# A change to a kernel

A Trainium2 kernel in raw Bass. Each change is traced through the code before it is run; then its result is given, and at the end why.

## The inputs

From the reference program:

~~~python
D_MODEL = 2048
BATCH = 1
SEQ = 512
DEPTH = 2
DEC_BATCH = 8
DEC_SEQ = 4
PAST_LEN = 2048
PAGE_SIZE = 128
N_META = 16
N_A_LAYERS = DEPTH // 2
N_B_LAYERS = DEPTH - N_A_LAYERS
GLA_HEADS = 4
GLA_KEY_DIM = D_MODEL // 2
GLA_VAL_DIM = D_MODEL
GLA_DK = GLA_KEY_DIM // GLA_HEADS
GLA_DV = GLA_VAL_DIM // GLA_HEADS
GATE_RANK = 16
GATE_LOGIT_NORM = 16.0
GLA_CHUNK = 64
GLA_IN_WIDTH = 2 * GLA_KEY_DIM + 2 * GLA_VAL_DIM + GATE_RANK
HEAD_DIM = 64
N_Q_HEADS = D_MODEL // HEAD_DIM
N_KV_HEADS = 8
GROUP = N_Q_HEADS // N_KV_HEADS
Q_WIDTH = N_Q_HEADS * HEAD_DIM
KV_WIDTH = N_KV_HEADS * HEAD_DIM
WINDOW = 128
BLOCK = 128
RMS_EPS = 1e-6
NEG_INF = -1e30
kernel_name = 'yoco_gla_swa_sink_step'
_drawn_inputs = setup_inputs
def setup_inputs(seed: int = 0) -> dict:
    key = jax.random.key(seed)
    ks = jax.random.split(key, 20)
    def nrm(k, shape, scale):
        return jax.random.normal(k, shape, jnp.float32) * scale
    win = min(WINDOW, PAST_LEN)
    return {
        'x_prompt': nrm(ks[0], (BATCH, SEQ, D_MODEL), 1.0),
        'x_sample': nrm(ks[1], (DEC_BATCH, DEC_SEQ, D_MODEL), 1.0),
        'state_gla': nrm(ks[2], (N_A_LAYERS, DEC_BATCH, GLA_HEADS, GLA_DK, GLA_DV), 1.0),
        'cache_k_win': nrm(ks[3], (DEC_BATCH, win, N_KV_HEADS, HEAD_DIM), 1.0),
        'cache_v_win': nrm(ks[4], (DEC_BATCH, win, N_KV_HEADS, HEAD_DIM), 1.0),
        'meta_tokens': nrm(ks[5], (N_META, D_MODEL), 1.0),
        'norm_a': 1.0 + nrm(ks[6], (N_A_LAYERS, D_MODEL), 0.02),
        'w_in_a': nrm(ks[7], (N_A_LAYERS, D_MODEL, GLA_IN_WIDTH), D_MODEL ** -0.5),
        'w_gk2_a': nrm(ks[8], (N_A_LAYERS, GATE_RANK, GLA_KEY_DIM), GATE_RANK ** -0.5),
        'b_gk2_a': nrm(ks[9], (N_A_LAYERS, GLA_KEY_DIM), 0.02),
        'onorm_a': 1.0 + nrm(ks[10], (N_A_LAYERS, GLA_DV), 0.02),
        'w_out_a': nrm(ks[11], (N_A_LAYERS, GLA_VAL_DIM, D_MODEL), GLA_VAL_DIM ** -0.5),
        'norm_kv': 1.0 + nrm(ks[12], (D_MODEL,), 0.02),
        'w_kv': nrm(ks[13], (D_MODEL, 2 * KV_WIDTH), D_MODEL ** -0.5),
        'norm_b': 1.0 + nrm(ks[14], (N_B_LAYERS, D_MODEL), 0.02),
        'w_in_b': nrm(ks[15], (N_B_LAYERS, D_MODEL, 2 * Q_WIDTH), D_MODEL ** -0.5),
        'sinks_b': nrm(ks[16], (N_B_LAYERS, N_Q_HEADS), 1.0),
        'w_out_b': nrm(ks[17], (N_B_LAYERS, Q_WIDTH, D_MODEL), Q_WIDTH ** -0.5),
        'norm_f': 1.0 + nrm(ks[18], (D_MODEL,), 0.02),
    }
def setup_inputs(seed=0):
    import zlib
    import numpy as np
    out = dict(_drawn_inputs(seed))
    spreads = {}
    factors = {'b_gk2_a': 6.489,
     'onorm_a': 5.239,
     'norm_kv': 2.926,
     'norm_b': 8.0,
     'sinks_b': 64.0,
     'norm_f': 8.055}
    for name, (base, spread) in spreads.items():
        noise = np.random.default_rng([zlib.crc32(name.encode()), seed]).standard_normal(out[name].shape)
        drawn = base * np.exp(spread * noise) if base else spread * noise
        out[name] = jnp.asarray(drawn.astype(out[name].dtype))
    for name, factor in factors.items():
        out[name] = (out[name] * factor).astype(out[name].dtype)
    return out
~~~

## The kernel

This version passes the check below. Parts that the changes do not touch are left out, as marked.

~~~python
import numpy as np
import concourse.bass as bass
from concourse import mybir
from contextlib import ExitStack
FP32 = mybir.dt.float32
FP16 = mybir.dt.float16
I32 = mybir.dt.int32
BF16 = mybir.dt.bfloat16
ALU = mybir.AluOpType
ACT = mybir.ActivationFunctionType
AX = mybir.AxisListType
P = 128
DM = 2048
NK = DM // P
SEQ, META, DB, DT = 512, 16, 8, 4
SMP = DB * DT
EXT = SMP + META
TOK = SEQ + EXT
HALF = TOK // 2
LIVE = SEQ + SMP
HALF_B = LIVE // 2
NT = SEQ // P
NB = NT + 1
HEADS, DK, DV = 4, 256, 512
KT, VT = DK // P, DV // P
RANK = 16
GN = 16.0
KV = 8
NORM_STEPS = 16
AR_WORDS = 22296
GRP = 4
HD = 64
EPS = 1e-6
# ... lines 34 to 50 left out
MAGIC = 0x5F3759DF
HI_EXP = 0x7F800000
X_MAX = 2.0 ** 10
W_MAX = 2.0 ** 15
def first(x):
    return isinstance(x, int) and x == 0
def head_unit_at(h, j):
    k = j - 2
    return U_HEAD * h + j, U_HEAD // 2 * h + j // 2, USES * h + k + 1 + (0 if k < 7 else 1 if k == 7 else 2)
# ... lines 60 to 65 left out
def consts_array():
    parts, where, at = [], {}, 0
# ... lines 68 to 103 left out
class Tally:
    def __init__(self, sem, base=0):
        self.sem, self.base, self.n = sem, base, 0
    def inc(self, ins):
        ins.then_inc(self.sem, 1)
        self.n += 1
    @property
    def value(self):
        return self.base + self.n
    def link(self, eng, ins):
        self.inc(ins)
        eng.wait_ge(self.sem, self.value)
def yoco_kernel(nc, I, OUTS):
    ctx = ExitStack()
    _, where = consts_array()
    with ctx:
        def sb(name, shape, dt=FP32):
            return ctx.enter_context(nc.sbuf_tensor(name, shape, dt))
        def sem(name):
            return ctx.enter_context(nc.semaphore(name))
        def sems(name, n):
            return [sem(f"{name}{k}") for k in range(n)]
        H = sb("H", [P, NK, TOK])
        O = sb("O", [P, NK, TOK])
        W = sb("W", [P, WR, NK, P])
        CST = sb("CST", [P, max(b for _, b in where.values())])
        ones = sb("ones", [P, P])
        RB = sb("RB", [P, TOK])
        GV = sb("GV", [P, 76])
        SK = sb("SK", [P, 4 * KV])
        SKR = sb("SKR", [P, KV])
        small = sb("small", [P, 72])
        wjunk = sb("wjunk", [P, DM], mybir.dt.bfloat16)[:]
# ... lines 137 to 139 left out
        undo = sb("undo", [P, 3, 4])
        GS = sb("GS", [P, 3])
        OS = sb("OS", [P, KV])
        out_fix = sb("out_fix", [P, 4])
        step = sb("step", [P, 3, 3])
# ... lines 145 to 147 left out
        ident = C("ident")
        G_A, G_KV, G_B, G_F, B_GK, G_O = 0, 16, 32, 48, 64, 72
        AR = sb("AR", [P, AR_WORDS])
        top = [0]
        def take(shape):
            n = int(np.prod(shape))
            v = AR[:, top[0]:top[0] + n]
            top[0] += n
            assert top[0] <= AR_WORDS, top
            if len(shape) == 2:
                v = v.rearrange("p (a b) -> p a b", a=shape[0])
            if len(shape) == 3:
                v = v.rearrange("p (a b c) -> p a b c", a=shape[0], b=shape[1])
            return v
# ... lines 162 to 168 stand in the diff
        sx = take([P])
        top[0] = 0
        Dd = take([2, KT * TOK])
        Dd = [Dd[:, n, :].rearrange("p (a b) -> p a b", a=KT) for n in range(2)]
        Tt = take([2, KT * TOK])
        Tt = [Tt[:, n, :].rearrange("p (a b) -> p a b", a=KT) for n in range(2)]
# ... lines 175 to 182 left out
        TH = take([2, TOK])
        att, attx = take([NT, P]), take([EXT])
        S = take([KT, DV])
# ... lines 186 to 191 stand in the diff
        glr = take([TOK])
        gk2 = take([DK])
        el = take([KT, NT + DB + 1])
# ... lines 195 to 202 left out
        to = take([4, TOK])
# ... lines 204 to 217 left out
        PP = [ctx.enter_context(nc.psum_tensor(f"PP{n}", [P, 2, 512], FP32)) for n in range(2)]
        BS = ctx.enter_context(nc.psum_tensor("BS", [P, 2, 512], FP32))
        B0, B1 = BS[:, 0, :], BS[:, 1, :]
        B2, B3 = [ctx.enter_context(nc.psum_tensor(f"B{n}", [P, 512], FP32)) for n in (2, 3)]
# ... lines 222 to 238 stand in the diff
        g_act, decay_exp = sem("g_act"), sem("decay_exp")
        d_ready, e_ready, t_ready = sem("d_ready"), sem("e_ready"), sem("t_ready")
        scores_done, scores_kept, attx_ready = sem("scores_done"), sem("scores_kept"), sem("attx_ready")
# ... lines 242 to 267 left out
        COLS = [slice(t * P, (t + 1) * P) for t in range(NT)] + [slice(SEQ, TOK)]
# ... lines 269 to 273 left out
        def PV(k, half=HALF):
# ... lines 275 to 277 left out
        def bank4(b, w=P):
            return b[:, 0:4 * w].rearrange("p (a n) -> p a n", a=4)
# ... lines 280 to 285 left out
        def over(ap, n, axis=1):
            shape = list(ap.shape)
# ... lines 288 to 292 left out
        def parts(buf, n):
            v = buf[:, n, :].bitcast(FP16)
            return v[:, 0:TOK], v[:, TOK:2 * TOK]
# ... lines 296 to 301 left out
        def alone(eng):
            eng.sem_inc(passed, 1)
        ss_c, ms_c, lg_c, rs_c, nt_c = (small[:, 40 + 5 * k:45 + 5 * k] for k in range(5))
        eps_c = small[:, 65:66]
# ... lines 306 to 325 stand in the diff
                elif not (isinstance(u, int) and u < 2):
# ... lines 327 to 338 stand in the diff
            w_out_a = I["w_out_a"][0].rearrange("(k p) n -> p k n", p=P)
            for n in range(NK):
                if n < 2:
                    sp.wait_ge(w_ready, 2 * (U_KV - 2 + n) + 2)
                elif n < 4:
                    sp.wait_ge(proj_done, NK + OUT_A - 3 + n)
                else:
                    sp.wait_ge(proj_done, NK + OUT_A + n - 3)
                sp.dma_start(W[:, n % WR, 0:K_A, :], w_out_a[:, 0:K_A, n * P:(n + 1) * P]).then_inc(w_in[n % WR], 16)
            for j in range(WR):
                sp.wait_ge(proj_done, NK + OUT_A + 12 + j + 1)
# ... lines 350 to 363 left out
        def _(pe):
            mm = nc.tensor.matmul
            def transpose(out, in_):
# ... lines 367 to 389 stand in the diff
                    pe.wait_ge(pp_free[j % 2], freed)
# ... lines 391 to 420 stand in the diff
                for k in range(*ks):
                    if k % (NK // 2) == 0:
                        pe.wait_ge(w_ready, 2 * u + 1 + 2 * k // NK)
                    if k == 0:
                        pe.wait_ge(pp_free[j % 2], 8 + half + use // 2)
# ... lines 426 to 428 left out
                    if fresh is not None:
                        pe.wait_ge(h_ready, fresh + k + 1)
# ... lines 431 to 541 left out
            def ext_base(i):
                pe.wait_ge(o_kept, 5 * i + 4)
                for v in range(VT):
                    last = mm(B0[:, v * EXT:(v + 1) * EXT], Vx[0:EXT, v * P:(v + 1) * P], attx[0:EXT, :],
                              start=(v == 0), stop=False, skip_group_check=True)
# ... lines 547 to 552 stand in the diff
                    pe.wait_ge(smp_new, 2 * DB * i + 2 * GRP)
                for j in range(GRP):
# ... lines 555 to 569 left out
            def seq_state(i, u):
# ... lines 571 to 576 left out
                for a, bank in enumerate((B2, B3)):
                    rows = slice(SMP * a, SMP * (a + 1))
                    last = mm(bank[:], kdm[rows, p, kt * P:(kt + 1) * P], Vs[rows, :], start=True, stop=True)
                last.then_inc(smp_u, 1)
            def out_early(a, b):
                for f in range(a, b):
# ... lines 583 to 591 left out
                    if k == K_A - 1:
                        last.then_inc(proj_done, 1)
            def head_step(i, h, more):
                rec, proj = i is not None, h is not None
                def piece(n, parts):
                    a, b = n * (NK // parts), (n + 1) * (NK // parts)
                    if proj:
                        head_unit(h, a // NK, (a % NK, (b - 1) % NK + 1), more)
                    else:
# ... lines 601 to 606 stand in the diff
                    elif rec:
                        kd_rows(i)
# ... lines 609 to 751 left out
            def group_step(i, g):
                att_, proj = i is not None, g is not None
# ... lines 754 to 802 left out
            for t in range(NT + 1):
                n = LIVE_WID[t]
                last = mm(B0[0:n, 2 * t:2 * t + 2], acc[:, LIVE_COLS[t]], ones[:, 0:2], start=True, stop=True)
            last.then_inc(ms_done, 1)
        @block.scalar
# ... lines 808 to 826 stand in the diff
                    act.wait_ge(block_summed, at[0] - 1)
                alone(act)
                x = W[:, j % 2].rearrange("p k n -> p (k n)")
                A(wjunk, x, ACT.Square, accum_out=WSUM[:, j % 2:j % 2 + 1]).then_inc(w_summed, 1)
            def unit_high(at, j):
                act.wait_ge(w_step, 6 * at[0] + 4)
                if not first(at[0]) and not (isinstance(at[0], int) and at[0] == 1):
                    act.wait_ge(proj_done, NK + at[2])
                for c in range(2):
                    ks = slice(c * NK // 2, (c + 1) * NK // 2)
                    A(w_parts(j % 2)[0][:, ks], W[:, j % 2, ks], ACT.Copy, scale=SCL[:, j % 4, 0:1]).then_inc(w_hi, 1)
            def prepare(at_fn, base, j, last=False):
                unit_high(at_fn(*base, j), j)
                if not last:
                    unit_sum(at_fn(*base, j + 1), j + 1)
            def prepare_high(at_fn, base, j):
                unit_high(at_fn(*base, j), j)
# ... lines 844 to 870 stand in the diff
                if after is not None:
                    act.wait_ge(*after)
                A(halves(o[:, 0:2 * cols]), PV(j, cols), ACT.Copy, scale=unscale(j))
                A(halves(th[:, j % 2, 0:2 * cols]), PV(j, cols), ACT.Tanh, scale=unscale(j, 2)).then_inc(pp_free[j % 2], 1)
# ... lines 875 to 938 left out
            def head_step(i, h, more):
                rec, proj = i is not None, h is not None
# ... lines 941 to 943 left out
                for n in range(8):
# ... lines 945 to 948 left out
                    if rec:
# ... lines 950 to 952 left out
                            end_decay(i)
                        elif n == 7:
# ... lines 955 to 962 stand in the diff
                    if proj and t % 2:
                        prepare_sum(head_unit_at, (h,), 6 + t // 2)
# ... lines 965 to 982 left out
                if proj:
                    prepare(head_unit_at, (h,), 11, last=not more)
                    q_tile(h, 0)
                    if more:
                        prepare(head_unit_at, (h,), 12)
                    q_tile(h, 1)
            head_step(None, 0, True)
            with act.Fori(0, HEADS - 2) as i:
                head_step(i, i + 1, True)
            head_step(HEADS - 2, HEADS - 1, False)
            head_step(HEADS - 1, None, False)
            def squares(half, base):
                with act.Fori(0, NK // 4) as i:
                    for j in range(4):
                        act.wait_ge(pp_free[j % 2], 8 + half + 2 * i + j // 2 + 1)
                        if j >= 2:
                            act.wait_ge(acc_done, base + 4 * i + j - 1)
                        A(sqa[:, j % 2, :], tile(H, 4 * i + j), ACT.Square).then_inc(sq_a, 1)
                    act.wait_ge(acc_done, base + 4 * i + 4)
# ... lines 1002 to 1063 left out
            def group_step(i, g):
                att_, proj = i is not None, g is not None
# ... lines 1066 to 1083 left out
                if att_:
# ... lines 1085 to 1087 left out
                    A(wjunk[:, 0:2 * LIVE].rearrange("p (a n) -> p a n", a=2), o, ACT.Square,
                      accum_out=OS[:, ds(i, 1)]).then_inc(o_summed, 1)
# ... lines 1090 to 1096 left out
            def out_tiles(i, more=True):
                for j in range(4):
# ... lines 1099 to 1105 left out
                    A(xg[:, j % 2, 0:LIVE], x2[:, j % 2, 0:LIVE], ACT.Copy,
                      scale=GV[:, ds(G_F + 4 * i + j, 1)]).then_inc(xg_ready, 1)
# ... lines 1108 to 1115 left out
            for t in (1, 3):
                act.wait_ge(n_dve, 7)
                A(YR[:, t, :], YR[:, t, :], ACT.Copy, scale=rs_c[:, t:t + 1]).then_inc(y_scaled, 1)
        @block.vector
        def _(dve):
            V = nc.vector
            TT, TS, STT = V.tensor_tensor, V.tensor_scalar, V.scalar_tensor_tensor
            V.memset(ones[:], 1.0)
            V.memset(eps_c, EPS)
            V.memset(small[:, 40:65], 1.0).then_inc(setup, 1)
            dve.wait_ge(setup, 1)
            def newton(y, x, tmp, tally):
                tally.link(dve, TT(tmp, y, y, ALU.mult))
# ... lines 1129 to 1146 stand in the diff
                tally.link(dve, TS(half.bitcast(I32), x.bitcast(I32), 1, None, ALU.logical_shift_right))
                tally.link(dve, TS(guess.bitcast(I32), half.bitcast(I32), -1, MAGIC, ALU.mult, ALU.add))
                tally.link(dve, TS(out.bitcast(I32), guess.bitcast(I32), HI_EXP, None, ALU.bitwise_and))
# ... lines 1150 to 1155 stand in the diff
            scale_of(GS[:], B3[:, 64:67], step[:, 0, :], step[:, 1, :], step[:, 2, :], X_MAX, gt)
            gt.link(dve, V.reciprocal(undo[:, :, 0], GS[:]))
            for k, f in ((1, 1.0), (2, 0.5), (3, 1 / 16)):
                gt.link(dve, TS(undo[:, :, k], undo[:, :, 0], f, None, ALU.mult))
# ... lines 1160 to 1169 stand in the diff
                dve.wait_ge(block_summed, u + 1)
                t = Tally(w_step, 6 * u)
                x, half, guess = (step[:, k, 0:1] for k in range(3))
                scale_of(SCL[:, j % 4, 0:1], total, x, half, guess, W_MAX, t)
                t.link(dve, V.reciprocal(x, SCL[:, j % 4, 0:1]))
                t.link(dve, TS(SCL[:, j % 4, 1:4], undo[:, norm, 1:4], x, None, ALU.mult))
            def unit_low(at, j, halves_=(0, 1)):
                for c in halves_:
                    ks = slice(c * NK // 2, (c + 1) * NK // 2)
                    high, low = w_parts(j % 2)
                    dve.wait_ge(w_hi, 2 * at[0] + c + 1)
                    STT(out=low[:, ks], in0=W[:, j % 2, ks], scalar=SCL[:, j % 4, 0:1], in1=high[:, ks], op0=ALU.mult,
                        op1=ALU.subtract).then_inc(w_ready, 1)
# ... lines 1183 to 1208 stand in the diff
                    op1=ALU.mult).then_inc(gate_done, 1)
            def head_gate(h, j):
                gate(tile(O, VT * h + j), TH, j, (pp_free[j % 2], 8 + 7 * h + j // 2 + 1))
            def head_v_keep(h, j):
                dve.wait_ge(vmain_done, 4 * h + j + 1)
                V.tensor_copy(Vn[:, :, j * P:(j + 1) * P], bank4(B1)).then_inc(vmain_kept, 1)
            def head_v_ext(h, j, after):
# ... lines 1216 to 1219 left out
                V.tensor_copy(Vx[0:EXT, j * P:(j + 1) * P], B1[0:EXT, 0:P]).then_inc(vn_kept, 1)
# ... lines 1221 to 1353 left out
            def head_step(i, h, more):
                rec, proj = i is not None, h is not None
                def prepare(j, part):
                    if part == 0:
                        unit_scale(head_unit_at(h, j), j, 0)
                    unit_low(head_unit_at(h, j), j, (part,))
# ... lines 1360 to 1370 left out
                for n in range(8):
                    if rec:
# ... lines 1373 to 1381 left out
                            end_qk(i)
                        elif n == 6:
                            take_scores(i, 7)
# ... lines 1385 to 1392 stand in the diff
                for t in range(NT):
                    if rec:
# ... lines 1395 to 1462 left out
            for j in range(8):
# ... lines 1464 to 1469 left out
                if j < 4:
# ... lines 1471 to 1473 left out
                    TS(halves(kdup[HD:P, 2 * j + 1, :]), PV(j)[HD:P], un, None, ALU.mult).then_inc(pp_free[j % 2], 1)
                elif j > 4:
                    v_keep(4 * HEADS, j - 5, Wn, Wx)
            dve.wait_ge(h_ready, 3 * NK)
# ... lines 1478 to 1484 stand in the diff
                    src = qB[a:a + HD, r // 2, SEQ:SEQ + SMP].rearrange("p (s t) -> p s t", t=DT)
                    V.tensor_copy(diag_view(Qz, DT * r, DT)[0:HD], src).then_inc(qz_ready, 1)
# ... lines 1487 to 1555 left out
            def group_step(i, g):
                att_, proj = i is not None, g is not None
# ... lines 1558 to 1569 left out
                for n in range(8):
# ... lines 1571 to 1578 left out
                    if proj:
                        at = group_unit_at(g, n // 2 + 1)
# ... lines 1581 to 1599 left out
            x, half, guess = (step[:, k, 0:1] for k in range(3))
# ... lines 1601 to 1635 left out
            for t in (0, 2, 4):
                n = LIVE_WID[t]
                TS(YR[0:n, t, :], YR[0:n, t, :], rs_c[0:n, t:t + 1], None, ALU.mult).then_inc(y_scaled_v, 1)
        @block.gpsimd
# ... lines 1640 to 1645 stand in the diff
                src = I["state_gla"][0, s].rearrange("h (k p) v -> h p k v", p=P)
                src = src[h] if isinstance(h, int) else src[ds(h, 1)].rearrange("h p k v -> (h p) k v")
                alone(pool)
                G.dma_start(S0[:, s % SR, :, :], src).then_inc(s0_in[s % SR], 16)
            def store_state(h, s):
                dst = OUTS[3][0, s].rearrange("h (k p) v -> h p k v", p=P)
# ... lines 1652 to 1665 stand in the diff
                                ALU.mult).then_inc(kdm_ready, 1)
            def head_step(i, more):
                if more:
                    pool.wait_ge(proj_done, NK + USES * i + 10)
                    alone(pool)
                    G.dma_start(gk2[0:RANK, :], gk[:, ds(DK * (i + 1), DK)]).then_inc(gk2_in, 16)
                pool.wait_ge(vn_kept, 4 * i + 4)
                for a in range(2):
                    alone(pool)
                    G.dma_start(Vs[SMP * a:SMP * (a + 1), :], Vx[0:SMP, :]).then_inc(vs_in, 16)
# ... lines 1676 to 1712 left out
            def residual(base, src, dst, half, cols):
# ... lines 1714 to 1717 left out
                def body(i, more):
                    for j in range(4):
                        n = 4 * i + j
                        pool.wait_ge(pp_free[j % 2], 8 + half + 2 * i + j // 2 + 1)
                        if more and src is not None:
                            s_ = src[ds(n + 4, 1)].rearrange("a p n -> (a p) n")
# ... lines 1724 to 1734 left out
                        G.tensor_tensor(acc[:, 0:cols], acc[:, 0:cols], sqa[:, j % 2, 0:cols], ALU.add).then_inc(acc_done, 1)
                    pool.wait_ge(acc_done, base + 4 * i + 4)
# ... lines 1737 to 1740 left out
            pool.wait_ge(rb_ready, 2)
            G.memset(acc[:], 0.0).then_inc(acc_zero, 1)
            pool.wait_ge(acc_zero, 2)
            w = OUTS[6], OUTS[7]
            for c_, name in enumerate(("cache_k_win", "cache_v_win")):
# ... lines 1746 to 1752 stand in the diff
                alone(pool)
                G.dma_start(w[1][s, P - DT:P].rearrange("t k d -> t (k d)"),
                            Wx[DT * s:DT * (s + 1), :]).then_inc(win_out, 16)
            pool.wait_ge(kw_kept, 2)
            G.dma_start(OUTS[4][0].rearrange("w k d -> w (k d)"), kwin).then_inc(win_out, 16)
# ... lines 1758 to 1816 left out
def kernel(**inputs):
# ... lines 1818 to 1821 left out
    for name in _INS:
        a = np.ascontiguousarray(inputs[name])
        arrays[f"in_{name}"] = a
        ins[name] = nc.dram_tensor(f"in_{name}", a.shape, mybir.dt.from_np(a.dtype), kind="ExternalInput").ap()
    table, _ = consts_array()
    arrays["in_consts"] = table
    ins["consts"] = nc.dram_tensor("in_consts", table.shape, FP32, kind="ExternalInput").ap()
# ... lines 1829 to 1832 left out
~~~

## The check

Each version is built for the chip and then run in the instruction-level simulator with its race detector on. The run must end, and the outputs must be finite and agree with the reference within bounds. A version can fail by a data race, a semaphore race, a deadlock, NaN or inf, wrong values, a read of memory that it has not written, or a refusal by the build. The simulator fills memory that was never written with NaN and refuses most reads of bytes that still belong to an earlier tile.

## Change 1, to the kernel above

~~~diff
--- before.py
+++ after.py
@@ -162,7 +162,6 @@
         XR = take([5, DM])
         junk = take([DM])
         tn = junk[:, 0:3 * TOK].rearrange("p (a b) -> p a b", a=3)
-        xt = take([2, TOK])
         NV = take([P])
         nv_sq = take([3 * NK])
         diag = take([5, P])
@@ -186,6 +185,9 @@
         S0 = take([SR, KT, DV])
         o_sb = take([2, VT * P])
         wglr = o_sb[:, 0, 0:NK * RANK].rearrange("p (a b) -> p a b", a=NK)
+        lr_sel = o_sb[:, 0, NK * RANK:NK * RANK + RANK]
+        lr_parts = o_sb[:, 1, 0:2 * NK * RANK].bitcast(FP16).rearrange("p (s a b) -> p s a b", s=2, a=NK)
+        lr_sum = Tt[0].rearrange("p k n -> p (k n)")[:, 0:TOK]
         sq = take([VT * P])
         rr, ra, rv = take([P]), take([P]), take([P])
         kdR = take([DK])
@@ -222,17 +224,20 @@
         x0T = nc.dram_tensor("x0T", (NK, P, TOK), FP32, kind="Internal").ap()
         x1T = nc.dram_tensor("x1T", (NK, P, TOK), FP32, kind="Internal").ap()
         cst_in, x_in, vec_in = sem("cst_in"), sems("x_in", 5), sem("vec_in")
+        id_in, xe_done, xe_kept = sem("id_in"), sem("xe_done"), sem("xe_kept")
+        lr_summed, lr_kept = sem("lr_summed"), sem("lr_kept")
         w_in, w_staged = sems("w_in", WR), sems("w_staged", 2)
         w_summed, block_summed, w_step = sem("w_summed"), sem("block_summed"), sem("w_step")
         w_hi, w_ready = sem("w_hi"), sem("w_ready")
         o_summed, os_ready, os_done, os_step = sem("o_summed"), sem("os_ready"), sem("os_done"), sem("os_step")
         gs_ready, gs_done, gs_step = sem("gs_ready"), sem("gs_done"), sem("gs_step")
+        t_even, t_odd = sem("t_even"), sem("t_odd")
         t_ready_x, x_hi, glr_step, gate_done = sem("t_ready_x"), sem("x_hi"), sem("glr_step"), sem("gate_done")
         wglr_in, gk2_in = sem("wglr_in"), sem("gk2_in")
         proj_done, pp_free = sem("proj_done"), sems("pp_free", 2)
         setup, sink_rows, passed, stage_step = sem("setup"), sem("sink_rows"), sem("passed"), sem("stage_step")
         vecs_done, vecs_kept = sem("vecs_done"), sem("vecs_kept")
-        row_ss, rs_act, rs_dve = sem("row_ss"), sem("rs_act"), sem("rs_dve")
+        row_ss, rs_dve = sem("row_ss"), sem("rs_dve")
         diag_ready, bc_done, rb_ready = sem("diag_ready"), sem("bc_done"), sem("rb_ready")
         h_ready, x0_out, glr_kept = sem("h_ready"), sems("x0_out", 2), sem("glr_kept")
         th_ready, vtr_done, vn_kept = sem("th_ready"), sem("vtr_done"), sem("vn_kept")
@@ -306,20 +311,12 @@
         block = ctx.enter_context(nc.Block())
         @block.sync
         def _(sp):
-            sp.dma_start(CST[:], I["consts"]).then_inc(cst_in, 16)
+            sp.dma_start(CST[:, 0:P], I["consts"][:, 0:P]).then_inc(id_in, 16)
+            sp.dma_start(XR[0:SMP, NT, :], I["x_sample"].rearrange("b t d -> (b t) d")).then_inc(x_in[NT], 16)
+            sp.dma_start(XR[SMP:EXT, NT, :], I["meta_tokens"]).then_inc(x_in[NT], 16)
             for t in range(NT):
                 sp.dma_start(XR[:, t, :], I["x_prompt"][0, t * P:(t + 1) * P, :]).then_inc(x_in[t], 16)
-            sp.dma_start(XR[0:SMP, NT, :], I["x_sample"].rearrange("b t d -> (b t) d")).then_inc(x_in[NT], 16)
-            sp.dma_start(XR[SMP:EXT, NT, :], I["meta_tokens"]).then_inc(x_in[NT], 16)
-            rows = ((G_A, "norm_a", NK), (G_B, "norm_b", NK), (B_GK, "b_gk2_a", KT * HEADS), (G_O, "onorm_a", VT))
-            for at, name, n in rows:
-                sp.dma_start(NV[at:at + n, :], I[name].rearrange("a (n p) -> (a n) p", p=P)).then_inc(vec_in, 16)
-            for at, name in ((G_KV, "norm_kv"), (G_F, "norm_f")):
-                sp.dma_start(NV[at:at + NK, :], I[name].rearrange("(n p) -> n p", p=P)).then_inc(vec_in, 16)
-            sp.dma_start(small[0:1, 0:32], I["sinks_b"]).then_inc(vec_in, 16)
-            sp.dma_start(small[0:KV, 32:36], I["sinks_b"].rearrange("a (g r) -> (a g) r", r=GRP)).then_inc(vec_in, 16)
             w_in_a = I["w_in_a"][0].rearrange("(k p) n -> p k n", p=P)
-            sp.dma_start(wglr, w_in_a[:, :, 6144:6144 + RANK]).then_inc(wglr_in, 16)
             def weights(u, j, src, col, whole=None):
                 if whole is not None:
                     sp.wait_ge(proj_done, NK + whole)
@@ -327,12 +324,18 @@
                     sp.wait_ge(w_ready, 2 * u - 2)
                 alone(sp)
                 sp.dma_start(W[:, j % 2, :, :], src[:, :, ds(col, P)]).then_inc(w_staged[j % 2], 16)
+            def tables():
+                rest = I["consts"].shape[1]
+                sp.dma_start(CST[:, P:rest], I["consts"][:, P:rest]).then_inc(cst_in, 16)
+                sp.dma_start(wglr, w_in_a[:, :, 6144:6144 + RANK]).then_inc(wglr_in, 16)
             def head_weights(h):
                 kinds = [4096 + h * DV, 4096 + h * DV + P, 4096 + h * DV + 2 * P, 4096 + h * DV + 3 * P,
                          2048 + h * DV, 2048 + h * DV + P, 2048 + h * DV + 2 * P, 2048 + h * DV + 3 * P,
                          1024 + h * DK, 1024 + h * DK + P, h * DK, h * DK + P]
                 for j, col in enumerate(kinds):
                     weights(head_unit_at(h, j)[0], j, w_in_a, col)
+                    if first(h) and j == 1:
+                        tables()
             head_weights(0)
             with sp.Fori(1, HEADS) as h:
                 head_weights(h)
@@ -367,23 +370,20 @@
                 k = in_.shape[0]
                 b = in_.start_partition() if callable(in_.start_partition) else in_.start_partition
                 return nc.tensor.transpose(out, in_, CST[b:b + k, b:b + k])
-            pe.wait_ge(cst_in, 16)
-            pe.wait_ge(vec_in, 128)
-            pe.wait_ge(setup, 1)
-            transpose(B2[:, 0:76], NV[0:76, :])
-            mm(B3[:, 0:32], ones[0:1, :], small[0:1, 0:32], start=True, stop=True)
-            pe.wait_ge(sink_rows, 1)
-            mm(B3[:, 32:40], sx[0:KV, :], ident[0:KV, 0:KV], start=True, stop=True).then_inc(vecs_done, 1)
-            def x_tile(n):
-                if n >= 2:
-                    pe.wait_ge(pp_free[n % 2], n // 2)
-                for t in range(NT):
-                    if n == 0:
-                        pe.wait_ge(x_in[t], 16)
-                    transpose(PP[n % 2][:, 0, COLS[t]], XR[:, t, n * P:(n + 1) * P])
-                if n == 0:
-                    pe.wait_ge(x_in[NT], 32)
-                transpose(PP[n % 2][:, 1, 0:EXT], XR[0:EXT, NT, n * P:(n + 1) * P]).then_inc(proj_done, 0 + 1)
+            pe.wait_ge(id_in, 16)
+            pe.wait_ge(x_in[NT], 32)
+            for n in range(NK):
+                last = transpose(BS[:, n // 8, (n % 8) * EXT:(n % 8 + 1) * EXT], XR[0:EXT, NT, n * P:(n + 1) * P])
+                if n % 8 == 7:
+                    last.then_inc(xe_done, 1)
+            def x_rows(t):
+                pe.wait_ge(x_in[t], 16)
+                for b in range(4):
+                    if t:
+                        pe.wait_ge(pp_free[b // 2], 2 * (t - 1) + 2 if t == NT - 1 else 2 * (t - 1) + b % 2 + 1)
+                    for n in range(4 * b, 4 * b + 4):
+                        last = transpose(PP[b // 2][:, b % 2, (n % 4) * P:(n % 4 + 1) * P], XR[:, t, n * P:(n + 1) * P])
+                    last.then_inc(proj_done, 1)
             def block_sum(u, j, out, freed=None):
                 pe.wait_ge(w_summed, u + 1)
                 if freed is not None:
@@ -391,30 +391,45 @@
                 alone(pe)
                 top_half = WSUM[:].bitcast(BF16)[:, 2 * (j % 2) + 1:2 * (j % 2) + 2]
                 mm(out, ones[:].bitcast(BF16)[:, 1:2 * P:2], top_half, start=True, stop=True).then_inc(block_summed, 1)
-            def low_rank(k):
-                pe.wait_ge(t_ready_x, k + 1)
-                for c, b in enumerate((B2, B3)):
-                    last = mm(b[0:RANK, 0:HALF], wglr[:, k, :], tn[:, k % 3, c * HALF:(c + 1) * HALF], start=(k == 0),
-                              stop=(k == NK - 1))
-                last.then_inc(glr_step, 1)
+            x_rows(0)
+            pe.wait_ge(vec_in, 128)
+            pe.wait_ge(setup, 1)
+            transpose(B2[:, 0:76], NV[0:76, :])
+            mm(B3[:, 0:32], ones[0:1, :], small[0:1, 0:32], start=True, stop=True)
+            x_rows(1)
+            pe.wait_ge(sink_rows, 1)
+            mm(B3[:, 32:40], sx[0:KV, :], ident[0:KV, 0:KV], start=True, stop=True).then_inc(vecs_done, 1)
+            x_rows(2)
             pe.wait_ge(vecs_kept, 2)
             pe.wait_ge(gs_ready, 2)
             mm(B3[:, 64:67], ones[:], GS[:], start=True, stop=True).then_inc(gs_done, 1)
-            x_tile(0)
-            x_tile(1)
+            x_rows(3)
+            block_sum(0, 0, B2[:, 0:1])
+            pe.wait_ge(xe_kept, 2)
             pe.wait_ge(diag_ready, 5)
             for t in range(NT):
                 mm(B0[:, COLS[t]], ones[:], diag[:, t, :], start=True, stop=True)
             mm(B1[:, 0:EXT], ones[0:EXT, :], diag[0:EXT, NT, 0:EXT], start=True, stop=True).then_inc(bc_done, 1)
-            pe.wait_ge(wglr_in, 16)
-            for n in range(2, NK):
-                x_tile(n)
-                low_rank(n - 2)
-                if n == 6:
-                    pe.wait_ge(rb_ready, 1)
-                    block_sum(0, 0, B0[:, 0:1])
-            low_rank(NK - 2)
-            low_rank(NK - 1)
+            def low_rank_total():
+                pe.wait_ge(lr_summed, 1)
+                pe.wait_ge(rb_ready, 1)
+                mm(B0[:, 0:1], ones[:], OS[:, 0:1], start=True, stop=True).then_inc(gs_done, 1)
+            def low_rank():
+                pe.wait_ge(gs_ready, 3)
+                wide = 2 * RANK
+                for r in range(NK // 4):
+                    for w, s_, x_, e in ((0, r == 0, 0, False), (0, False, 1, False), (1, False, 0, r == NK // 4 - 1)):
+                        for c, b in enumerate((B2, B3)):
+                            for q in range(4):
+                                k = 4 * r + q
+                                last = mm(b[wide * q:wide * (q + 1), 0:HALF], lr_parts[:, w, k, :],
+                                          parts(H, k)[x_][:, c * HALF:(c + 1) * HALF], start=s_, stop=e)
+                last.then_inc(glr_step, 1)
+            def low_rank_join():
+                pe.wait_ge(lr_kept, 3)
+                for c, b in enumerate((B0, B1)):
+                    last = mm(b[0:RANK, 0:HALF], lr_sel, lr_sum[:, c * HALF:(c + 1) * HALF], start=True, stop=True)
+                last.then_inc(glr_step, 1)
             def project(at, j, use, half, src, fresh=None, ks=(0, NK), after=None, cols=HALF):
                 u = at[0]
                 w_high, w_low = w_parts(j % 2)
@@ -547,6 +562,7 @@
                 last.then_inc(extbase, 1)
             def seq_read(i, g):
                 if g == 0:
+                    pe.wait_ge(cst_in, 16)
                     pe.wait_ge(qs_ready, i + 1)
                     pe.wait_ge(s_ready, 10 * i + 10)
                 else:
@@ -601,6 +617,8 @@
                         out_early(a, b)
                 for n in range(8):
                     piece(n, 2)
+                    if first(h) and n in (1, 5, 7):
+                        (low_rank_total, low_rank, low_rank_join)[n // 3]()
                     if rec and n < 7:
                         scores(i, n)
                         n == 6 and scores(i, 7)
@@ -808,19 +826,19 @@
         def _(act):
             A = nc.scalar.activation
             act.wait_ge(setup, 1)
-            for t in range(NT + 1):
+            for s, t in enumerate((NT, 0, 1, 2, 3)):
                 n = WID[t]
                 act.wait_ge(x_in[t], 16 if t < NT else 32)
-                if t:
-                    act.wait_ge(row_ss, t)
+                if s:
+                    act.wait_ge(row_ss, s)
                 A(junk[0:n, :], XR[0:n, t, :], ACT.Square, accum_out=ss_c[0:n, t:t + 1]).then_inc(row_ss, 1)
-            act.wait_ge(rs_dve, 1)
-            A(lg_c, ms_c, ACT.Ln).then_inc(rs_act, 1)
-            act.wait_ge(rs_act, 1)
-            A(rs_c, lg_c, ACT.Exp, scale=-0.5).then_inc(rs_act, 1)
-            act.wait_ge(vecs_done, 1)
-            A(SK[:], B3[:, 0:32], ACT.Copy, scale=-1.0).then_inc(vecs_kept, 1)
-            A(SKR[:], B3[:, 32:40], ACT.Copy, scale=-1.0).then_inc(vecs_kept, 1)
+                if s == 3:
+                    act.wait_ge(vecs_done, 1)
+                    A(SK[:], B3[:, 0:32], ACT.Copy, scale=-1.0).then_inc(vecs_kept, 1)
+                    A(SKR[:], B3[:, 32:40], ACT.Copy, scale=-1.0).then_inc(vecs_kept, 1)
+            for b in (2, 3):
+                act.wait_ge(proj_done, 4 * NT - 3 + b)
+                nc.scalar.copy(O[:, 4 * b:4 * b + 4, COLS[3]], bank4(PP[1][:, b % 2, :])).then_inc(pp_free[1], 1)
             def unit_sum(at, j):
                 act.wait_ge(w_staged[j % 2], 16 * (at[1] + 1))
                 if not (isinstance(at[0], int) and at[0] < 2):
@@ -844,27 +862,36 @@
             def prepare_sum(at_fn, base, j):
                 unit_sum(at_fn(*base, j), j)
             def x_high(buf, src, n, base, cols=TOK):
-                act.wait_ge(t_ready_x, base + n + 1)
+                act.wait_ge(t_ready_x, base - NK + n + 1)
                 A(parts(buf, n)[0][:, 0:cols], src, ACT.Copy).then_inc(x_hi, 1)
-            for n in range(NK + 1):
-                if n < NK:
-                    act.wait_ge(proj_done, n + 1)
-                    if n >= 2:
-                        act.wait_ge(t_ready_x, n - 1)
-                        act.wait_ge(x0_out[n % 2], 16 * (n // 2))
-                    nc.scalar.copy(xt[:, n % 2, 0:SEQ], PP[n % 2][:, 0, :])
-                    nc.scalar.copy(xt[:, n % 2, SEQ:TOK], PP[n % 2][:, 1, 0:EXT]).then_inc(pp_free[n % 2], 1)
-                if n:
-                    x_high(H, tn[:, (n - 1) % 3, :], n - 1, 0)
-                if n == 4:
-                    unit_sum(head_unit_at(0, 0), 0)
-                if n == 8:
-                    prepare(head_unit_at, (0,), 0)
-            act.wait_ge(glr_step, NK)
-            for b in range(2):
-                act.wait_ge(x0_out[b], 8 * NK)
-            A(glr[0:RANK, 0:HALF], B2[0:RANK, 0:HALF], ACT.Copy, scale=undo[0:RANK, 0, 1:2]).then_inc(g_act, 1)
-            A(glr[0:RANK, HALF:TOK], B3[0:RANK, 0:HALF], ACT.Copy, scale=undo[0:RANK, 0, 1:2]).then_inc(glr_kept, 1)
+            unit_sum(head_unit_at(0, 0), 0)
+            act.wait_ge(bc_done, 1)
+            nc.scalar.copy(RB[:, 0:SEQ], B0[:])
+            nc.scalar.copy(RB[:, SEQ:TOK], B1[:, 0:EXT]).then_inc(rb_ready, 1)
+            unit_high(head_unit_at(0, 0), 0)
+            for n in range(NK):
+                act.wait_ge((t_even, t_odd)[n % 2], n // 2 + 1)
+                A(parts(H, n)[0], tn[:, n % 3, :], ACT.Copy, scale=GV[:, G_A + n:G_A + n + 1]).then_inc(x_hi, 1)
+                if n == 1:
+                    unit_sum(head_unit_at(0, 1), 1)
+                if n == 10:
+                    unit_high(head_unit_at(0, 1), 1)
+            act.wait_ge(wglr_in, 16)
+            act.wait_ge(w_summed, 2)
+            A(wjunk[:, 0:NK * RANK].rearrange("p (a b) -> p a b", a=NK), wglr, ACT.Square, accum_out=OS[:, 0:1]).then_inc(lr_summed, 1)
+            act.wait_ge(lr_summed, 1)
+            act.wait_ge(x0_out[0], 16)
+            def low_rank_high():
+                act.wait_ge(gs_step, 15)
+                A(lr_parts[:, 0, :, 0:RANK], wglr, ACT.Copy, scale=out_fix[:, 0:1]).then_inc(lr_kept, 1)
+            def low_rank_keep():
+                act.wait_ge(glr_step, 1)
+                for c, b in enumerate((B2, B3)):
+                    nc.scalar.copy(lr_sum[:, c * HALF:(c + 1) * HALF], b[:, 0:HALF]).then_inc(lr_kept, 1)
+            def low_rank_out():
+                act.wait_ge(glr_step, 2)
+                A(glr[0:RANK, 0:HALF], B0[0:RANK, 0:HALF], ACT.Copy, scale=out_fix[0:RANK, 1:2]).then_inc(g_act, 1)
+                A(glr[0:RANK, HALF:TOK], B1[0:RANK, 0:HALF], ACT.Copy, scale=out_fix[0:RANK, 1:2]).then_inc(glr_kept, 1)
             G0 = 1
             def gate(o, th, j, done, after=None, cols=HALF):
                 act.wait_ge(proj_done, NK + done)
@@ -955,8 +982,10 @@
                             kd_keep(i)
                     if proj and n == 7:
                         prepare_sum(head_unit_at, (h,), 5)
-                    if proj and n % 2 == 0:
+                    if proj and n % 2 == 0 and not (first(h) and n == 0):
                         prepare_high(head_unit_at, (h,), n // 2 + 1)
+                    if first(h) and n in (2, 5, 7):
+                        (low_rank_high, low_rank_keep, low_rank_out)[n // 3]()
                     if proj and n in (3, 5, 7):
                         head_gate(h, n // 2)
                 for t in range(NT):
@@ -1129,18 +1158,20 @@
                 tally.link(dve, TT(tmp, tmp, x, ALU.mult))
                 tally.link(dve, TS(tmp, tmp, -0.5, 1.5, ALU.mult, ALU.add))
                 tally.link(dve, TT(y, y, tmp, ALU.mult))
+            for b in range(2):
+                dve.wait_ge(xe_done, b + 1)
+                V.tensor_copy(O[:, 8 * b:8 * b + 8, SEQ:TOK], BS[:, b, 0:8 * EXT].rearrange("p (n e) -> p n e", n=8)).then_inc(xe_kept, 1)
+            def x_rows(t, banks=(0, 1, 2, 3)):
+                for b in banks:
+                    dve.wait_ge(proj_done, 4 * t + b + 1)
+                    V.tensor_copy(O[:, 4 * b:4 * b + 4, COLS[t]], bank4(PP[b // 2][:, b % 2, :])).then_inc(pp_free[b // 2], 1)
+            x_rows(0)
             dve.wait_ge(vec_in, 128)
             V.tensor_copy(sx[0:KV, :].rearrange("p (s r t) -> p s r t", r=GRP, t=DT),
                           small[0:KV, 32:36].unsqueeze(1).unsqueeze(3).broadcast_to([KV, DB, GRP, DT])).then_inc(sink_rows, 1)
-            dve.wait_ge(row_ss, NT + 1)
+            x_rows(1)
+            dve.wait_ge(vecs_done, 1)
             c = Tally(rs_dve)
-            c.link(dve, TS(ms_c, ss_c, 1.0 / DM, EPS, ALU.mult, ALU.add))
-            dve.wait_ge(rs_act, 2)
-            newton(rs_c, ms_c, nt_c, c)
-            dve.wait_ge(cst_in, 16)
-            for t in range(NT + 1):
-                TS(diag[:, t, :], ident, rs_c[:, t:t + 1], None, ALU.mult).then_inc(diag_ready, 1)
-            dve.wait_ge(vecs_done, 1)
             c.link(dve, V.tensor_copy(GV[:], B2[:, 0:76]))
             def scale_of(out, total, x, half, guess, factor, tally):
                 tally.link(dve, TS(x, total, factor ** -2, 1e-36, ALU.mult, ALU.max))
@@ -1150,6 +1181,7 @@
             gt = Tally(gs_ready)
             gt.link(dve, TT(nv_sq, GV[:, 0:3 * NK], GV[:, 0:3 * NK], ALU.mult))
             gt.link(dve, V.tensor_reduce(GS[:], nv_sq.rearrange("p (a n) -> p a n", a=3), AX.X, ALU.add))
+            x_rows(2)
             dve.wait_ge(vecs_kept, 2)
             dve.wait_ge(gs_done, 1)
             gt = Tally(gs_step)
@@ -1160,10 +1192,16 @@
             gt.link(dve, TT(GV[:, 0:3 * NK].rearrange("p (a n) -> p a n", a=3), GV[:, 0:3 * NK].rearrange(
                 "p (a n) -> p a n", a=3), GS[:].unsqueeze(2).broadcast_to([P, 3, NK]), ALU.mult))
             c.link(dve, TS(GV[:, G_O:G_O + VT], GV[:, G_O:G_O + VT], 0.5, None, ALU.mult))
-            dve.wait_ge(bc_done, 1)
-            V.tensor_copy(RB[:, 0:SEQ], B0[:])
-            V.tensor_copy(RB[:, SEQ:TOK], B1[:, 0:EXT]).then_inc(rb_ready, 1)
-            dve.wait_ge(rb_ready, 1)
+            x_rows(3, (0, 1))
+            dve.wait_ge(row_ss, NT + 1)
+            c.link(dve, TS(ms_c, ss_c, 1.0 / DM, EPS, ALU.mult, ALU.add))
+            c.link(dve, TS(nt_c.bitcast(I32), ms_c.bitcast(I32), 1, None, ALU.logical_shift_right))
+            c.link(dve, TS(rs_c.bitcast(I32), nt_c.bitcast(I32), -1, MAGIC, ALU.mult, ALU.add))
+            for _ in range(3):
+                newton(rs_c, ms_c, nt_c, c)
+            dve.wait_ge(id_in, 16)
+            for t in range(NT + 1):
+                TS(diag[:, t, :], ident, rs_c[:, t:t + 1], None, ALU.mult).then_inc(diag_ready, 1)
             def unit_scale(at, j, norm, total=None):
                 u = at[0]
                 total = PP[j % 2][:, 1, 300:301] if total is None else total
@@ -1183,26 +1221,49 @@
             def x_low(buf, src, n, base, cols=TOK):
                 dve.wait_ge(x_hi, base + n + 1)
                 TT(parts(buf, n)[1][:, 0:cols], src, parts(buf, n)[0][:, 0:cols], ALU.subtract).then_inc(h_ready, 1)
-            for n in range(NK + 1):
-                if n < NK:
-                    dve.wait_ge(pp_free[n % 2], n // 2 + 1)
-                    if n >= 3:
-                        dve.wait_ge(glr_step, n - 2)
-                        dve.wait_ge(h_ready, n - 2)
-                    STT(out=tn[:, n % 3, :], in0=xt[:, n % 2, :], scalar=GV[:, G_A + n:G_A + n + 1], in1=RB[:],
-                        op0=ALU.mult, op1=ALU.mult).then_inc(t_ready_x, 1)
-                if n:
-                    x_low(H, tn[:, (n - 1) % 3, :], n - 1, 0)
+            unit_scale(head_unit_at(0, 0), 0, 0, B2[:, 0:1])
+            for b in range(2):
+                dve.wait_ge(pp_free[b], 8)
+            dve.wait_ge(rb_ready, 1)
+            def x_tile(n):
+                if n >= 3:
+                    dve.wait_ge(h_ready, n - 2)
+                TT(tn[:, n % 3, :], O[:, n, :], RB[:], ALU.mult).then_inc(t_even, 1)
+            x_tile(0)
+            unit_low(head_unit_at(0, 0), 0, (0,))
+            for n in range(NK):
+                if n + 1 < NK and n % 2:
+                    x_tile(n + 1)
+                dve.wait_ge(x_hi, n + 1)
+                STT(out=parts(H, n)[1], in0=tn[:, n % 3, :], scalar=GV[:, G_A + n:G_A + n + 1], in1=parts(H, n)[0], op0=ALU.mult,
+                    op1=ALU.subtract).then_inc(h_ready, 1)
+                if n == 4:
+                    unit_low(head_unit_at(0, 0), 0, (1,))
                 if n == 8:
-                    unit_scale(head_unit_at(0, 0), 0, 0, B0[:, 0:1])
-                if n == 9:
-                    unit_low(head_unit_at(0, 0), 0)
-            for b in range(2):
-                dve.wait_ge(x0_out[b], 8 * NK)
+                    unit_scale(head_unit_at(0, 1), 1, 0)
+                if n in (13, 15):
+                    unit_low(head_unit_at(0, 1), 1, (n // 2 - 6,))
+            dve.wait_ge(cst_in, 16)
             dve.wait_ge(h_ready, NK)
             V.memset(att[:, :, :].rearrange("p t n -> p (t n)"), 0.0)
             V.memset(attx, 0.0).then_inc(setup, 1)
-            dve.wait_ge(setup, 2)
+            V.memset(lr_parts.rearrange("p s a b -> p (s a b)"), 0.0).then_inc(setup, 1)
+            TT(lr_sel, ident[:, 0:RANK], ident[:, SMP:SMP + RANK], ALU.add).then_inc(setup, 1)
+            dve.wait_ge(setup, 4)
+            for q in range(2, 4):
+                TT(lr_sel, lr_sel, ident[:, SMP * q:SMP * q + RANK], ALU.add).then_inc(setup, 1)
+                dve.wait_ge(setup, 3 + q)
+            def low_rank_scale():
+                dve.wait_ge(gs_done, 2)
+                t = Tally(gs_step, 9)
+                x, half, guess = (step[:, k, 0:1] for k in range(3))
+                scale_of(out_fix[:, 0:1], B0[:, 0:1], x, half, guess, W_MAX, t)
+                t.link(dve, V.reciprocal(x, out_fix[:, 0:1]))
+                t.link(dve, TS(out_fix[:, 1:2], undo[:, 0, 1:2], x, None, ALU.mult))
+            def low_rank_low():
+                dve.wait_ge(lr_kept, 1)
+                STT(out=lr_parts[:, 1, :, 0:RANK], in0=wglr, scalar=out_fix[:, 0:1], in1=lr_parts[:, 0, :, 0:RANK], op0=ALU.mult,
+                    op1=ALU.subtract).then_inc(gs_ready, 1)
             def gate(o, th, j, ready, cols=TOK):
                 dve.wait_ge(*ready)
                 STT(out=o[:, 0:cols], in0=th[:, j % 2, 0:cols], scalar=1.0, in1=o[:, 0:cols], op0=ALU.add,
@@ -1385,8 +1446,10 @@
                             take_ext(i)
                         elif n == 7:
                             meta_state(i)
-                    if proj:
+                    if proj and not (first(h) and n < 2):
                         prepare(n // 2 + 1, n % 2)
+                    if first(h) and n in (2, 4):
+                        (low_rank_scale, low_rank_low)[n // 2 - 1]()
                     if proj and n % 2:
                         head_gate(h, n // 2)
                     early(8 * n, 8 * n + 8)
@@ -1478,7 +1541,7 @@
             V.memset(Wm, 0.0).then_inc(setup, 1)
             V.memset(Qz[0:HD].rearrange("p s n -> p (s n)"), 0.0).then_inc(setup, 1)
             v_keep(4 * HEADS, 3, Wn, Wx)
-            dve.wait_ge(setup, 4)
+            dve.wait_ge(setup, 8)
             def spread_q(i):
                 for r in range(GRP):
                     a = HD * (r % 2)
@@ -1640,6 +1703,13 @@
         def _(pool):
             G = nc.gpsimd
             G.memset(acc[:], 0.0).then_inc(acc_zero, 1)
+            rows = ((G_A, "norm_a", NK), (G_B, "norm_b", NK), (B_GK, "b_gk2_a", KT * HEADS), (G_O, "onorm_a", VT))
+            for at, name, n in rows:
+                G.dma_start(NV[at:at + n, :], I[name].rearrange("a (n p) -> (a n) p", p=P)).then_inc(vec_in, 16)
+            for at, name in ((G_KV, "norm_kv"), (G_F, "norm_f")):
+                G.dma_start(NV[at:at + NK, :], I[name].rearrange("(n p) -> n p", p=P)).then_inc(vec_in, 16)
+            G.dma_start(small[0:1, 0:32], I["sinks_b"]).then_inc(vec_in, 16)
+            G.dma_start(small[0:KV, 32:36], I["sinks_b"].rearrange("a (g r) -> (a g) r", r=GRP)).then_inc(vec_in, 16)
             gk = I["w_gk2_a"][0]
             G.dma_start(gk2[0:RANK, :], gk[:, 0:DK]).then_inc(gk2_in, 16)
             def load_state(h, s):
@@ -1652,14 +1722,23 @@
                 dst = dst[h] if isinstance(h, int) else dst[ds(h, 1)].rearrange("h p k v -> (h p) k v")
                 alone(pool)
                 G.dma_start(dst, S0[:, s % SR, :, :]).then_inc(s0_out[s % SR], 16)
+            for b in range(2):
+                pool.wait_ge(pp_free[b], 8)
+            pool.wait_ge(xe_kept, 2)
+            pool.wait_ge(rb_ready, 1)
+            for n in range(1, NK, 2):
+                if n >= 3:
+                    pool.wait_ge(h_ready, n - 2)
+                G.tensor_tensor(tn[:, n % 3, :], O[:, n, :], RB[:], ALU.mult).then_inc(t_odd, 1)
+                if n % 4 == 3:
+                    m = n // 4
+                    alone(pool)
+                    G.dma_start(x0T[4 * m:4 * m + 4].rearrange("n p t -> p n t"), O[:, 4 * m:4 * m + 4, :]).then_inc(x0_out[m and 1], 16)
             for s in range(SR):
                 load_state(0, s)
-            for n in range(NK):
-                pool.wait_ge(pp_free[n % 2], n // 2 + 1)
-                alone(pool)
-                G.dma_start(x0T[n], xt[:, n % 2, :]).then_inc(x0_out[n % 2], 16)
-            for b in range(2):
-                pool.wait_ge(x0_out[b], 8 * NK)
+            pool.wait_ge(x0_out[0], 16)
+            pool.wait_ge(x0_out[1], 48)
+            pool.wait_ge(cst_in, 16)
             def own_keys(i, p):
                 alone(pool)
                 G.tensor_scalar(kdm[0:2 * SMP, p, :], kdR[0:2 * SMP, :], C("pair_of", 0, 2 * SMP)[:, p:p + 1], None,
@@ -1746,7 +1825,7 @@
                 alone(pool)
                 G.dma_start(w[c_][:, 0:P - DT], I[name][:, DT:P]).then_inc(win_out, 16)
             pool.wait_ge(vn_kept, 4 * HEADS + 4)
-            pool.wait_ge(setup, 3)
+            pool.wait_ge(setup, 7)
             G.dma_start(Wm[P - META:P, :], Wx[SMP:EXT, :]).then_inc(vm_in, 16)
             G.dma_start(OUTS[5][0].rearrange("w k d -> w (k d)"), Wn[:, NT - 1, :]).then_inc(win_out, 16)
             for s in range(DB):
~~~

### Trace

1. Hunks in order.
 - `xt` goes; NV, nv_sq, diag and sx slide down 1120 words.
 - New views: `lr_sel`, `lr_parts` (o_sb) and `lr_sum` (Tt[0]).
 - Semaphores: id_in, xe_done, xe_kept, lr_summed, lr_kept, t_even and t_odd added; rs_act removed.
 - sync: identity columns and row loads first; the other tables after unit 1; vector loads move to gpsimd.
 - PE: ext transposes into BS, row-major transposes into PP, low rank rebuilt in fp16 quadrants inside head 0.
 - ACT: square order, two PP copies, RB copy, H high parts, low-rank pieces.
 - DVE: xe and x copies to O, rsqrt by bits, x_tile, low-rank scale and low part, setup counts 8 and 7.
 - Pool: odd tn tiles, four x0T stores from O.

2. PP handshake. For t=0, PE fills four banks and raises proj_done to 4. DVE copies each bank at `4 * t + b + 1`, leaving pp_free at 2,2. At t=1, PE waits 1,2,1,2; at t=2, 3,4,3,4. At t=3 every bank waits for 6. DVE takes banks 0 and 1. ACT takes 2 and 3 at proj_done 15 and 16, giving pp_free[1] 7 and 8. Can ACT's increments mix with DVE's? PE produces 15 only after pp_free[1] reached 6, so they cannot. Final values are 8, 8 and proj_done 16 = NK, the bases later code uses.

3. Small PSUM users. The ext transposes put 8*48=384 columns in each BS bank, and DVE reads bank b after xe_done b+1. PE's B0/B1 broadcast waits xe_kept 2. B2 receives NV, DVE copies GV after vecs_done, and `block_sum(0, 0, B2[:, 0:1])` follows PE's waits for vecs_kept 2 and gs_ready 2. B3[64:67] waits for both ACT copies. No bank is shared by two engines at once.

4. Startup cycle check. ACT's fourth square is followed by vecs_done; that needs x_rows(1), DVE's first copies and sink_rows, none of which need ACT. DVE issues x_rows(2) before waiting vecs_kept and gs_done, and PE issues x_rows(2) before waiting vecs_kept and gs_ready. block_sum(0) needs w_summed 1, which ACT gives after its PP copies. diag needs row_ss 5. No cycle appears.

5. Vectors: 4+2+2 DMAs give 128. Rows 0..75 of NV are all written. Identity is at CST columns 0:P, as `CST[b:b + k, b:b + k]` shows, and id_in covers it.

6. rsqrt. nt_c = ms_c>>1, rs_c = MAGIC - nt_c, the idiom of scale_of without the mask. The integer operands go through fp32, losing a few low bits. About 3.5% initial error falls to about 2e-3, then 5e-6, then rounding. Each operation is linked. Unwritten ext rows hold the memset 1.0. Values stay good.

7. tn ring. Even tiles come from DVE, odd from Pool, three slots. Pool n=3 waits h_ready 1, the STT of tile 0 in slot 0. DVE x_tile(4), issued at n=3, waits h_ready 2, tile 1. Pool n=15 waits 13, tile 12. The STT n waits x_hi n+1, so ACT's read is over too. ACT n=2 waits t_even 2, from x_tile(2) issued at DVE n=1; ACT n=3 waits t_odd 2, from Pool n=3. Progress holds, and at n=15 no x_tile(16) is issued. Junk and O are ordered by diag_ready, bc_done and rb_ready.

8. Unit 1 prepared in that loop: ACT sums it at n=1; DVE scales at n=8, needing block_summed 2 from PE; ACT waits w_step 10 at n=10. PE can already project unit 0: w_ready 1 comes before the loop, w_ready 2 at n=4, and h_ready 9 exists at DVE n=8. Whether PE's second block sum stands early enough in unit 0 is in lines left out; this stays a modest deadlock risk. Parts at n=13 and 15 use c=0 and c=1.

9. Low-rank numbers. gs_step after the vectors: 4+1+3+1=9. The new tally from 9 gives 4+1+1, so 15, as ACT waits. lr_kept goes 1, then 3. glr_step goes 1, then 2; gs_ready 3; gs_done 2. Slots: PE n=1,5,7; ACT n=2,5,7; DVE n=2,4, each indexing 0,1,2 (or 0,1). PE low_rank at n=5 follows DVE n=4; ACT keep at n=5 needs only PE piece 5. This closes without a cycle.

10. Low-rank math. lr_parts has 2*16*32 fp16 elements = 512 words, one o_sb row. It is zeroed before ACT writes columns 0:16. Each q writes a 32-partition quadrant, started once per bank and quadrant at r=0. The Trainium skill's PSUM page says the first matmul clears a bank by quadrant, so the four open groups do not clear one another. lr_sel adds identity columns at 0,32,64,96 with waits 4,5,6; the join sums the four. Scale is undone by out_fix[1]. The terms high*high, high*low and low*high match.

11. setup: 1, attx 2, lr_parts 3, lr_sel 4, 5, 6, Wm 7, Qz 8. The changed waits 8 and 7 agree. x_high subtracts NK because t_ready_x no longer counts the first phase.

12. CST remainder: waits stand on DVE and Pool, and on PE in seq_read. Other PE readers are left out, though most would follow DVE data produced after its cst_in wait.

13. Does O get overwritten while x0T is being stored? Stores m=0..3 read tiles 4m..4m+3; m=0 raises x0_out[0] to 16, the others x0_out[1] to 48. Head 0 gates write tiles 0..3, behind ACT's `act.wait_ge(x0_out[0], 16)`. Head 1 writes tiles 4..7, and ACT no longer waits x0_out[1]; only Pool does, before its head work. The DMA page says completion needs the semaphore. A link from Pool's later increments to ACT's tile-4 gate would order it; printed Pool head work raises vs_in and kdm_ready, whose consumers before that gate are left out. In time the store precedes by a whole head of projection. The question remains open as a possible race.

14. Space and overlay: xt only shrinks the early overlay. S0 was already loaded without waiting on that overlay, so it lies clear. lr_sum covers XR rows already transposed and is read before glr_kept.

15. Weighing: every count in the printed lines agrees. The riskiest access is the head 1 write to O tiles 4..7 against the x0T stores, with only Pool's `pool.wait_ge(x0_out[1], 48)` as printed closure; next is unit 1's block sum. Neither is a shown failure, so a pass is forecast, with a data race as the main alternative.

Verdict before the run: it passes the check (chance of passing: 64 in 100).

### Result

The version failed with a data race.

~~~text
RaceCondition: Single-core race (core 0)
WRITE(O) without proper synchronization with prior op READ(O) that updates x0_out1 to 16, but this WRITE only waited on x0_out1 >= 0. The prior op is SDMA packets on SWDGE queue 0 (qPoolDynamic) engines 0,1,2,3,4,5,6,7,8,9,10,11,12,13,14,15 (#10 on engine 0).
Prior Instruction I-15685 :  PL DMACopy out=[dt.float32@x0T_set+286720:[[560, 128], [71680, 4], [1, 560]]] in=[dt.float32@O_set+2240:[[8960, 128], [560, 4], [1, 560]]] queue=qPoolDynamic mode=Copy oob_is_err=True cce_op=AluOpType.bypass single_packet=False ant_dge_precooked=False  update:S[x0_out1]+=16
Current Instruction I-9959 : ACT Activation out=[dt.float32@O_set:R[Activation_tmp_9957][[8960, 128], [1, 560]]] in=[dt.float32@PP0_set:[[1024, 128], [512, 2], [1, 280]], 0, dt.float32@SCL_set+1:[[16, 128], [1, 1]], 0] func=ActivationFunctionType.Copy 
~~~

## Trying a fix

Step 13 found it. The message's source offset 2240 is 4 * 560, the store `m` = 1 of `O` tiles 4 to 7. ACT's gate copy (I-9959) overwrites there with `x0_out1` unwaited. ACT must wait for 48, all three stores, beside its `x0_out[0]` wait.

~~~diff
--- before.py
+++ after.py
@@ -882,4 +882,5 @@
             act.wait_ge(lr_summed, 1)
             act.wait_ge(x0_out[0], 16)
+            act.wait_ge(x0_out[1], 48)
             def low_rank_high():
                 act.wait_ge(gs_step, 15)
~~~

The wait stands before every gate write of ACT, and 48 is the sum of the stores m = 1, 2 and 3. ACT's loop has by then consumed Pool's last odd tile, and Pool issues the last store without needing ACT again, so no cycle arises. DVE's gate follows ACT through `pp_free`. Head 0 seems to have run clean; a fault further on, hidden by this race, or wrong values remain the main risk. Chance of passing: 83 in 100.

The patched version passed the check.

The run confirms that the missing order was the only fault the check meets; the patched version was not run on a chip. The patch cures the race with more order than needed: ACT now waits before head 0, whose gates write only tiles 0 to 3. So ACT's part of head 0 can no longer overlap the last stores. The wait could stand after `head_step(None, 0, True)`, before the loop that writes tile 4.

## Why change 1 failed

The deciding rule is in the Trainium skill's DMA page: only the full count of a completion semaphore shows that all of a DMA's data has landed, and data that has landed has been read from its source. Before the change the stores read `xt`, not `O`, and both ACT and DVE waited for `8 * NK` on each `x0_out`. On a chip the order is equally missing, but head 0's whole projection lies between, so damage is unlikely; not run.

The trace in hindsight. Step 13 had the right pair of accesses, but left the question open on the hope of a link through `vs_in` or `kdm_ready`, and offered elapsed time as comfort, which orders nothing. Step 15 called Pool's `pool.wait_ge(x0_out[1], 48)` the "printed closure", though a wait on Pool holds ACT only if ACT then waits, directly or through other engines, for something that Pool raises after it.

The printed code spoke against the link, but some consumers stand in lines left out; the race message settled that none orders this write. Pool's head-0 work serves recurrence 0, which runs inside `head_step(i, i + 1, True)` alongside head 1's projection and gates. The first ACT call, `head_step(None, 0, True)`, has no recurrence to consume it. The removed lines `act.wait_ge(x0_out[b], 8 * NK)` for both b, against one new wait on index 0, showed the gap.

The deadlock risk kept in step 8 did not materialise: the patched version passes with unit 1's block sum unchanged.

To carry over. When a change makes a DMA read a buffer that is written again, list every later writer of each slice. Each must be ordered after that DMA, for instance by its own wait for the DMA's full semaphore count or by a wait on an increment that another engine raises after such a wait, as DVE's gate is ordered through ACT and `pp_free`.
